# Operand-sum preparation for the two FFN matmuls moved to half-width tiles spread over the last output-projection block and the first FFN loop, with buffers rehoused to make room

A Trainium2 kernel in Tile, reviewed for correctness before it was run.

## The reference

~~~python
import math
import jax, jax.numpy as jnp
from jax import lax
import numpy as np
D_MODEL = 1024
BATCH = 1
SEQ = 2048
DEPTH = 1
D_MIX = 2 * D_MODEL
HEAD_DIM = 64
A_WIDTH = D_MIX // 4
A_HEADS = A_WIDTH // HEAD_DIM
B_WIDTH = D_MIX // 4
B_HEADS = B_WIDTH // HEAD_DIM
C_WIDTH = D_MIX // 2
C_HEADS = C_WIDTH // HEAD_DIM
CONV_A_WIDTH = 31
GMLP_CHUNK = 128
SSM_STATE = 128
SSM_GROUPS = 2
SSM_CONV = 4
SSD_CHUNK = 128
D_CONV_C = C_WIDTH + 2 * SSM_GROUPS * SSM_STATE
D_IN_PROJ = 2 * A_WIDTH + 2 * B_WIDTH + C_WIDTH + D_CONV_C + C_HEADS
D_FF = 4 * D_MODEL
EPS = 1e-5
kernel_name = "hybrid_conv_gmlp_ssd_trunk"
def rmsnorm(x, g):
    xf = x.astype(jnp.float32)
    y = xf * lax.rsqrt(jnp.mean(xf * xf, axis=-1, keepdims=True) + EPS)
    return (y * g.astype(jnp.float32)).astype(x.dtype)
def head_layernorm(x, g, b, n_heads):
    lead = x.shape[:-1]
    xf = x.astype(jnp.float32).reshape(*lead, n_heads, -1)
    mu = jnp.mean(xf, axis=-1, keepdims=True)
    xc = xf - mu
    var = jnp.mean(xc * xc, axis=-1, keepdims=True)
    y = (xc * lax.rsqrt(var + EPS)).reshape(*lead, -1)
    return (y * g.astype(jnp.float32) + b.astype(jnp.float32)).astype(x.dtype)
def causal_dwconv(x, w, b):
    k, c = w.shape
    y = lax.conv_general_dilated(
        x, w[:, None, :].astype(x.dtype), window_strides=(1,), padding=[(k - 1, 0)],
        dimension_numbers=("NWC", "WIO", "NWC"), feature_group_count=c)
    return y + b.astype(x.dtype)
def conformer_mixer(a_val, a_gate, conv_w, conv_b, ln_g, ln_b):
    h = a_val * jax.nn.sigmoid(a_gate)
    h = causal_dwconv(h, conv_w, conv_b)
    h = head_layernorm(h, ln_g, ln_b, A_HEADS)
    return jax.nn.silu(h)
def gmlp_mixer(u, v, ln_g, ln_b, w_s, b_s):
    u = jax.nn.gelu(u, approximate=False)
    v = jax.nn.gelu(v, approximate=False)
    v = head_layernorm(v, ln_g, ln_b, B_HEADS)
    bsz, s, _ = v.shape
    nc = s // GMLP_CHUNK
    v = v.reshape(bsz, nc, GMLP_CHUNK, B_HEADS, HEAD_DIM)
    mask = jnp.tril(jnp.ones((GMLP_CHUNK, GMLP_CHUNK), dtype=bool))
    w = jnp.where(mask, w_s, jnp.zeros_like(w_s))
    mix = jnp.einsum("hts,bcshp->bcthp", w, v) + b_s.T[:, :, None]
    return (u.reshape(v.shape) * mix).reshape(bsz, s, B_WIDTH)
def ssd_chunked(x, dt, A, B, C):
    bsz, s, h, p = x.shape
    g, n = B.shape[2], B.shape[3]
    hg = h // g
    nc = s // SSD_CHUNK
    l = SSD_CHUNK
    xc = (x * dt[..., None]).reshape(bsz, nc, l, g, hg, p)
    a_cs = jnp.cumsum((dt * A).reshape(bsz, nc, l, g, hg), axis=2)
    Bc = B.reshape(bsz, nc, l, g, n)
    Cc = C.reshape(bsz, nc, l, g, n)
    a_t = jnp.moveaxis(a_cs, 2, -1)
    seg = a_t[..., :, None] - a_t[..., None, :]
    mask = jnp.tril(jnp.ones((l, l), dtype=bool))
    L = jnp.exp(jnp.where(mask, seg, -jnp.inf))
    CB = jnp.einsum("bclgn,bcsgn->bcgls", Cc, Bc)
    y_diag = jnp.einsum("bcghls,bcsghp->bclghp", CB[:, :, :, None] * L, xc)
    decay_states = jnp.exp(a_cs[:, :, -1:] - a_cs)
    states = jnp.einsum("bclgn,bclghp->bcghpn", Bc, xc * decay_states[..., None])
    chunk_decay = jnp.exp(a_cs[:, :, -1])
    def step(carry, inp):
        st, dec = inp
        return carry * dec[..., None, None] + st, carry
    init = jnp.zeros((bsz, g, hg, p, n), x.dtype)
    _, prev = lax.scan(step, init, (jnp.moveaxis(states, 1, 0), jnp.moveaxis(chunk_decay, 1, 0)))
    prev = jnp.moveaxis(prev, 0, 1)
    y_off = jnp.einsum("bclgn,bcghpn->bclghp", Cc, prev) * jnp.exp(a_cs)[..., None]
    return (y_diag + y_off).reshape(bsz, s, h, p)
def mamba2_mixer(z, xbc, dt_raw, conv_w, conv_b, dt_bias, a_log, d_skip, norm_g):
    xbc = jax.nn.silu(causal_dwconv(xbc, conv_w, conv_b))
    xs, Bm, Cm = jnp.split(xbc, [C_WIDTH, C_WIDTH + SSM_GROUPS * SSM_STATE], axis=-1)
    bsz, s, _ = xs.shape
    xs = xs.astype(jnp.float32).reshape(bsz, s, C_HEADS, HEAD_DIM)
    Bm = Bm.astype(jnp.float32).reshape(bsz, s, SSM_GROUPS, SSM_STATE)
    Cm = Cm.astype(jnp.float32).reshape(bsz, s, SSM_GROUPS, SSM_STATE)
    dt = jax.nn.softplus(dt_raw.astype(jnp.float32) + dt_bias.astype(jnp.float32))
    A = -jnp.exp(a_log.astype(jnp.float32))
    y = ssd_chunked(xs, dt, A, Bm, Cm) + d_skip.astype(jnp.float32)[:, None] * xs
    y = y.reshape(bsz, s, C_WIDTH) * jax.nn.silu(z.astype(jnp.float32))
    yg = y.reshape(bsz, s, SSM_GROUPS, -1)
    yg = yg * lax.rsqrt(jnp.mean(yg * yg, axis=-1, keepdims=True) + EPS)
    y = yg.reshape(bsz, s, C_WIDTH) * norm_g.astype(jnp.float32)
    return y.astype(z.dtype)
def setup_inputs(seed: int = 0) -> dict:
    key = jax.random.key(seed)
    ks = jax.random.split(key, 24)
    f32 = jnp.float32
    def nrm(k, shape, scale):
        return jax.random.normal(k, shape, f32) * scale
    dt0 = jnp.exp(jax.random.uniform(ks[13], (DEPTH, C_HEADS), f32) * (math.log(0.1) - math.log(0.001)) + math.log(0.001))
    return {
        "x": nrm(ks[0], (BATCH, SEQ, D_MODEL), 1.0),
        "norm1_g": 1.0 + nrm(ks[1], (DEPTH, D_MODEL), 0.02),
        "w_in": nrm(ks[2], (DEPTH, D_MODEL, D_IN_PROJ), D_MODEL ** -0.5),
        "conv_a_w": nrm(ks[3], (DEPTH, CONV_A_WIDTH, A_WIDTH), CONV_A_WIDTH ** -0.5),
        "conv_a_b": nrm(ks[4], (DEPTH, A_WIDTH), 0.02),
        "ln_a_g": 1.0 + nrm(ks[5], (DEPTH, A_WIDTH), 0.02),
        "ln_a_b": nrm(ks[6], (DEPTH, A_WIDTH), 0.02),
        "ln_b_g": 1.0 + nrm(ks[7], (DEPTH, B_WIDTH), 0.02),
        "ln_b_b": nrm(ks[8], (DEPTH, B_WIDTH), 0.02),
        "w_spatial": nrm(ks[9], (DEPTH, B_HEADS, GMLP_CHUNK, GMLP_CHUNK), GMLP_CHUNK ** -0.5),
        "b_spatial": 1.0 + nrm(ks[10], (DEPTH, B_HEADS, GMLP_CHUNK), 0.1),
        "conv_c_w": nrm(ks[11], (DEPTH, SSM_CONV, D_CONV_C), SSM_CONV ** -0.5),
        "conv_c_b": nrm(ks[12], (DEPTH, D_CONV_C), 0.02),
        "dt_bias": dt0 + jnp.log(-jnp.expm1(-dt0)),
        "a_log": jnp.log(jax.random.uniform(ks[14], (DEPTH, C_HEADS), f32, 1.0, 16.0)),
        "d_skip": 1.0 + nrm(ks[15], (DEPTH, C_HEADS), 0.1),
        "norm_c_g": 1.0 + nrm(ks[16], (DEPTH, C_WIDTH), 0.02),
        "w_out": nrm(ks[17], (DEPTH, D_MIX, D_MODEL), D_MIX ** -0.5),
        "norm2_g": 1.0 + nrm(ks[18], (DEPTH, D_MODEL), 0.02),
        "w_ff1": nrm(ks[19], (DEPTH, D_MODEL, D_FF), D_MODEL ** -0.5),
        "w_ff2": nrm(ks[20], (DEPTH, D_FF, D_MODEL), D_FF ** -0.5),
        "final_g": 1.0 + nrm(ks[21], (D_MODEL,), 0.02),
    }
def reference(x, norm1_g, w_in, conv_a_w, conv_a_b, ln_a_g, ln_a_b, ln_b_g, ln_b_b,
              w_spatial, b_spatial, conv_c_w, conv_c_b, dt_bias, a_log, d_skip, norm_c_g,
              w_out, norm2_g, w_ff1, w_ff2, final_g):
    split_idx = [A_WIDTH, 2 * A_WIDTH, 2 * A_WIDTH + B_WIDTH, 2 * A_WIDTH + 2 * B_WIDTH,
                 2 * A_WIDTH + 2 * B_WIDTH + C_WIDTH, 2 * A_WIDTH + 2 * B_WIDTH + C_WIDTH + D_CONV_C]
    for i in range(DEPTH):
        h = rmsnorm(x, norm1_g[i])
        proj = h @ w_in[i]
        a_val, a_gate, b_u, b_v, z, xbc, dt_raw = jnp.split(proj, split_idx, axis=-1)
        ya = conformer_mixer(a_val, a_gate, conv_a_w[i], conv_a_b[i], ln_a_g[i], ln_a_b[i])
        yb = gmlp_mixer(b_u, b_v, ln_b_g[i], ln_b_b[i], w_spatial[i], b_spatial[i])
        yc = mamba2_mixer(z, xbc, dt_raw, conv_c_w[i], conv_c_b[i], dt_bias[i], a_log[i],
                          d_skip[i], norm_c_g[i])
        x = x + jnp.concatenate([ya, yb, yc], axis=-1) @ w_out[i]
        h = rmsnorm(x, norm2_g[i])
        x = x + jnp.square(jax.nn.relu(h @ w_ff1[i])) @ w_ff2[i]
    return rmsnorm(x, final_g)
_first_inputs = setup_inputs
def setup_inputs(seed=0):
    import zlib
    import numpy as np
    out = dict(_first_inputs(seed))
    spreads = {}
    factors = {'conv_a_b': 6.085,
     'ln_a_g': 8.0,
     'ln_a_b': 8.0,
     'ln_b_g': 8.0,
     'ln_b_b': 8.0,
     'conv_c_b': 3.49,
     'd_skip': 2.77,
     'norm_c_g': 5.148,
     'norm2_g': 3.688,
     'final_g': 2.755}
    for name, (base, spread) in spreads.items():
        noise = np.random.default_rng([zlib.crc32(name.encode()), seed]).standard_normal(out[name].shape)
        drawn = base * np.exp(spread * noise) if base else spread * noise
        out[name] = __import__('jax').numpy.asarray(drawn.astype(out[name].dtype))
    for name, factor in factors.items():
        out[name] = (out[name] * factor).astype(out[name].dtype)
    return out
_narrow_inputs = setup_inputs
def setup_inputs(seed=0):
    out = dict(_narrow_inputs(seed))
    wider = {'ln_a_g': 4.78,
     'ln_a_b': 4.78,
     'ln_b_g': 7.91,
     'ln_b_b': 8.15,
     'b_spatial': 8.88,
     'norm_c_g': 4.0,
     'final_g': 3.12}
    for name, times in wider.items():
        mean = out[name].mean()
        out[name] = (mean + times * (out[name] - mean)).astype(out[name].dtype)
    return out
_drawn_inputs = setup_inputs
def setup_inputs(seed=0):
    import zlib
    import numpy as np
    out = dict(_drawn_inputs(seed))
    spreads = {}
    factors = {}
    for name, (base, spread) in spreads.items():
        noise = np.random.default_rng([zlib.crc32(name.encode()), seed]).standard_normal(out[name].shape)
        drawn = base * np.exp(spread * noise) if base else spread * noise
        out[name] = __import__('jax').numpy.asarray(drawn.astype(out[name].dtype))
    for name, factor in factors.items():
        out[name] = (out[name] * factor).astype(out[name].dtype)
    return out
~~~

## The kernel before

This version passed the check below.

Parts that the change does not touch are left out, as marked.

~~~python
import contextlib
from contextlib import ExitStack
import concourse.bass as bass
import concourse.tile as tile
from concourse import mybir
from concourse.masks import make_identity
from concourse._compat import with_exitstack
F32 = mybir.dt.float32
F32R = mybir.dt.float32r
AF = mybir.ActivationFunctionType
ALU = mybir.AluOpType
PSUM = bass.MemoryType.PSUM
DRAM = bass.MemoryType.DRAM
P = 128
S = 2048
D = 1024
T = 1024
NHALF = S // T
NB = T // 512
KT = D // P
NCH = T // P
EPS = 1e-5
A_OFF, U_OFF, V_OFF, Z_OFF, X_OFF, DT_OFF = 0, 1024, 1536, 2048, 3072, 4608
TAPS_A = 31
TAPS_C = 4
FB = 2
ORDER = ("a0 x8 x10 d0 x0 x1 a1 x2 x3 z0 z1 z2 z3 s0 a2 x9 x11 x4 x5 z4 a3 x6 x7 b0 b1 z5 b2 b3 z6 z7 s1",) * NHALF
RAWB = 4
EVAC, PRI_S, PRI_L, PRI_X = 600, 60, 150, 300
LAG_S, LAG_A1, LAG_A2, LAG_B1, LAG_B2, LAG_N, LAG_DT, LAG_H = 3000, 12000, 5000, 1000, 5000, 5000, 20000, 4000
LAG_I, LAG_E, LAG_X = 16000, 6000, -6000
# ... lines 32 to 38 left out
):
# ... lines 40 to 43 left out
    def pool(stack, name, bufs=1, **kw):
        return stack.enter_context(tc.tile_pool(name=name, bufs=bufs, **kw))
    dram = pool(ctx, "dram", space=DRAM)
    y_d = [dram.tile([2 * D, T], F32, name=f"y_d{h}") for h in range(NHALF)]
    xbc_d = [dram.tile([1536, T], F32, name=f"xbc_d{h}") for h in range(NHALF)]
    zs_d = [dram.tile([D, T], F32, name=f"zs_d{h}") for h in range(NHALF)]
    acs_d = [dram.tile([P, P], F32, name=f"acs_d{h}") for h in range(NHALF)]
    x1_d = [dram.tile([T, D], F32, name=f"x1_d{h}") for h in range(NHALF)]
    h2_d = [dram.tile([D, T], F32, name=f"h2_d{h}") for h in range(NHALF)]
    const = pool(ctx, "const")
    opst = ctx.enter_context(ExitStack())
    opnd = pool(opst, "opnd", bufs=KT * NB, reuse_waits="tile")
    mixers = ctx.enter_context(ExitStack())
    constm = pool(mixers, "constm")
    ssd = pool(mixers, "ssd", bufs=2, reuse_waits="tile")
    ph2 = ctx.enter_context(ExitStack())
    wp = pool(ph2, "wp", bufs=2, side="right", reuse_waits="tile")
    ph1 = ctx.enter_context(ExitStack())
    cv = pool(ph1, "cv", bufs=2, side="right", reuse_waits="tile")
    psb_stack = ctx.enter_context(ExitStack())
    psb = pool(psb_stack, "psb", bufs=2, space=PSUM)
    psa_stack = ctx.enter_context(ExitStack())
    psa = pool(psa_stack, "psa", bufs=2, space=PSUM, side="right")
    def hi_lo(name):
        return (opnd.tile([P, 512], F32R, tag="hi", name=f"hi_{name}"),
                opnd.tile([P, 512], F32R, tag="lo", name=f"lo_{name}"))
    ident = const.tile([P, P], F32, name="ident")
    make_identity(nc, ident)
    mhalf = const.tile([P, 16], F32, name="mhalf")
    nc.vector.memset(mhalf, -0.5)
    vecs = const.tile([P, 56], F32, name="vecs")
    N1, N2, NG, CAB, LAG, LAB, LBG, LBB, CCB = 0, 8, 16, 24, 28, 32, 36, 40, 44
    tri = constm.tile([P, P], F32, name="tri")
# ... lines 77 to 79 left out
    ones = constm.tile([P, P], F32, name="ones")
    nc.vector.memset(ones, 1.0)
    cen = constm.tile([P, P], F32, name="cen")
# ... lines 83 to 86 left out
    avg512 = constm.tile([P, 2], F32, name="avg512")
    nc.vector.memset(avg512, 1.0 / 512)
    caw = constm.tile([P, TAPS_A * 4], F32, name="caw")
    ccw = constm.tile([P, TAPS_C * 12], F32, name="ccw")
    dsk = constm.tile([P, 8], F32, name="dsk")
    dtb = constm.tile([P, 16], F32, name="dtb")
    sel = constm.tile([P, 16], F32, name="sel")
# ... lines 94 to 96 left out
    negA = constm.tile([P, 16], F32, name="negA")
    bsp = constm.tile([P, 4, P], F32, name="bsp")
    wsT = constm.tile([P, 8, P], F32, name="wsT")
    def setup_load(rows):
        st = cv.tile([P, P], F32, tag="sm", name="st", bufs=3)
# ... lines 102 to 104 left out
    def setup_tr(st, n, dst):
        tp = psb.tile([P, 512], F32, tag="tr", name="tp")
# ... lines 107 to 110 left out
    def setup_rest():
# ... lines 112 to 120 left out
        dbc = cv.tile([P, 16], F32, tag="v8", name="dbc")
# ... lines 122 to 128 left out
        wsp = cv.tile([P, 8, P], F32, tag="aa", name="wsp", bufs=1)
# ... lines 130 to 138 left out
    def setup_spatial(wsp):
        yield clk.pe + 1500
        for q in range(2):
            tp = psb.tile([P, 512], F32, tag="tr", name="tpw")
# ... lines 143 to 146 left out
        for q in range(2):
            tp = psb.tile([P, 512], F32, tag="tr", name="tpr")
# ... lines 149 to 180 left out
    def finish(keys):
        while any(g[2] in keys for g in gens):
            clk.pe = max(clk.pe, min(g[0] for g in gens if g[2] in keys))
            pump()
    def spawn(gen, key):
        gens.append([clk.pe, gen, key])
    def evac():
        return tc.high_priority(offset=EVAC)
    def split_w(pl, src, nk, ncol, tag, name, rk, bufs=2, rbufs=2, rpl=None):
        hi = pl.tile([P, nk, ncol], F32R, tag=tag + "hi", name=f"whi_{name}", bufs=bufs)
        lo = pl.tile([P, nk, ncol], F32R, tag=tag + "lo", name=f"wlo_{name}", bufs=bufs)
        sv = src.rearrange("(k p) c -> p k c", p=P)
        with evac():
            for k0 in range(0, nk, rk):
                raw = (rpl or pl).tile([P, rk, ncol], F32, tag=tag + "raw", name=f"wraw_{name}_{k0}", bufs=rbufs)
# ... lines 196 to 210 left out
    def load_split(src, name, g=None):
        hi, lo = hi_lo(name)
        raw = const.tile([P, 512], F32, tag="raw", name=f"raw_{name}", bufs=RAWB)
# ... lines 214 to 223 left out
        return hi, lo
    def rstd_of(ss, n, scale, eps_first=True):
        nc.gpsimd.tensor_scalar(ss, ss, scale, EPS, op0=ALU.mult, op1=ALU.add)
        nc.gpsimd.tensor_tensor(ss, ss, mhalf[:, 0:n], op=ALU.pow)
# ... lines 228 to 231 left out
    ystat = constm.tile([P, NHALF * NCH * 2], F32, name="ystat")
    def ssd_load(h, c, g):
# ... lines 234 to 236 left out
        xch = ssd.tile([P, 6, P], F32, tag="xch", name=f"xch_{u}")
# ... lines 238 to 240 left out
        zs = ssd.tile([P, 4, P], F32, tag="zs", name=f"zs_{u}")
        nc.sync.dma_start(zs, zs_d[h].rearrange("(j p) t -> p j t", p=P)[:, 4 * g:4 * g + 4, tok])
        abc = ssd.tile([P, 8, P], F32, tag="abc", name=f"abc_{u}")
# ... lines 244 to 246 left out
    def ssd_s1(w, old):
# ... lines 248 to 251 left out
        tr = psb.tile([P, 512], F32, tag="tr", name=f"tr_{u}")
        nc.tensor.matmul(tr[:, 0:P], bT, cT, start=True, stop=True)
        nc.tensor.transpose(out=tr[:, P:2 * P], in_=bT, identity=ident)
        tx = psb.tile([P, 512], F32, tag="tr", name=f"tx_{u}")
# ... lines 256 to 260 left out
        cbm = ssd.tile([P, P], F32, tag="cbm", name=f"cbm_{u}")
        nc.vector.tensor_mul(cbm, tr[:, 0:P], tri)
        V(P)
        btok = ssd.tile([P, P], F32, tag="btok", name=f"btok_{u}")
        nc.scalar.copy(btok, tr[:, P:2 * P])
        A(P)
        xdt = ssd.tile([P, 512], F32, tag="xdt", name=f"xdt_{u}")
# ... lines 268 to 271 left out
        dec = ssd.tile([P, 16], F32, tag="dec", name=f"dec_{u}")
# ... lines 273 to 277 left out
        xdec = ssd.tile([P, 512], F32, tag="xdec", name=f"xdec_{u}", bufs=1)
# ... lines 279 to 281 left out
        e_t = ssd.tile([P, 8, P], F32, tag="e", name=f"e_{u}")
# ... lines 283 to 290 left out
        if not w["first"]:
            cx = ssd.tile([P, 4, P], F32, tag="cx", name=f"cx_{u}")
# ... lines 293 to 299 left out
    def ssd_s2(w):
        u, g, first, xdt, e_t, cx, xch = w["u"], w["g"], w["first"], w["xdt"], w["e"], w["cx"], w["xch"]
        if not first:
            op = psb.tile([P, 512], F32, tag="st", name=f"op_{u}", bufs=1)
# ... lines 304 to 310 left out
        yp = psb.tile([P, 512], F32, tag="y", name=f"yp_{u}", bufs=1)
# ... lines 312 to 317 left out
        y2 = ssd.tile([P, 4, P], F32, tag="y2", name=f"y2_{u}")
# ... lines 319 to 329 left out
        sq = ssd.tile([P, 4, P], F32, tag="sq", name=f"sq_{u}", bufs=1)
# ... lines 331 to 336 left out
    def ssd_state(w):
        u, g, first = w["u"], w["g"], w["first"]
        if not w["last"]:
            sp = psb.tile([P, 512], F32, tag="st", name=f"sp_{u}", bufs=1)
            nc.tensor.matmul(sp, w["btok"], w["xdec"], start=True, stop=True)
            clk.pe += 858
            if first:
                prev[g] = ssd.tile([P, 512], F32, tag=f"prev{g}", name=f"prev{g}", bufs=1)
# ... lines 345 to 359 left out
    def ssd_half(h, g):
# ... lines 361 to 364 left out
        for i in range(n + 2):
# ... lines 366 to 372 left out
            with tc.high_priority(offset=PRI_S):
                if i < n:
                    ssd_s1(ws[i], old)
                elif old is not None:
                    ssd_s3(old, psb.tile([P, 512], F32, tag="tr", name=f"vp_{old['u']}"))
# ... lines 378 to 380 left out
    halo_a = constm.tile([P, 4, TAPS_A - 1], F32, name="halo_a")
    halo_c = constm.tile([P, 12, TAPS_C - 1], F32, name="halo_c")
    nc.vector.memset(halo_a, 0.0)
    nc.vector.memset(halo_c, 0.0)
    def norm1_load(h, nb, where):
        xs = []
        ss = constm.tile([P, 4], F32, tag="ss", name=f"ss_{h}_{nb}", bufs=2)
        for i, (pl, tag, n, bufs) in enumerate(where):
            r0 = h * T + nb * 512 + i * P
            parts = []
            junk = cv.tile([P, D], mybir.dt.bfloat16, tag="junk", name=f"junk_{h}_{nb}_{i}", bufs=1)
            for c0 in range(0, D, n):
                xt = pl.tile([P, n], F32, tag=tag, name=f"xt_{h}_{nb}_{i}_{c0}", bufs=bufs)
# ... lines 394 to 396 left out
                else:
                    s2 = constm.tile([P, 1], F32, tag="ssb", name=f"ssb_{h}_{nb}_{i}")
# ... lines 399 to 408 left out
    def norm1_tr(hT, xs, nb):
        hT[nb] = []
        for k in range(KT):
# ... lines 412 to 414 left out
            tp = pl.tile([P, 512], F32, tag=tag, name="tpx")
# ... lines 416 to 425 left out
    def proj(hT, w, n):
# ... lines 427 to 429 left out
        ps = psa.tile([P, 512], F32, tag="mm", name="mm")
# ... lines 431 to 436 left out
        return ps
    def centred(src, name):
        with tc.high_priority(offset=PRI_L):
            return centred_(src, name)
    def centred_(src, name):
        pc = psa.tile([P, 512], F32, tag="ln", name=f"pc_{name}")
# ... lines 443 to 445 left out
        sq = cv.tile([P, 512], F32, tag="sq", name=f"sq_{name}")
        nc.scalar.activation(sq, pc, AF.Square)
        t = A(512)
        v8 = cv.tile([P, 8], F32, tag="v8", name=f"v8_{name}")
# ... lines 450 to 457 left out
    def gen_a(h, t, ht):
        while a_done[0] < 4 * h + t:
            yield clk.pe + 1000
        acc = cv.tile([P, T], F32, tag="aa", name=f"ca_{h}_{t}", bufs=1)
# ... lines 462 to 471 left out
        for n in range(NB):
# ... lines 473 to 476 left out
            tp = psa.tile([P, 512], F32, tag="ln", name=f"ta_{h}_{t}_{n}")
# ... lines 478 to 480 left out
            yt = cv.tile([P, 512], F32, tag="yt", name=f"ya_{h}_{t}_{n}")
# ... lines 482 to 485 left out
    def seg_a(h, hT, t):
# ... lines 487 to 489 left out
        ht = cv.tile([P, TAPS_A - 1 + T], F32, tag="ha", name=f"ht_{h}_{t}", bufs=2)
# ... lines 491 to 493 left out
        def gate(n):
            pg = proj(hT, wg, n)
            sgs[n] = cv.tile([P, 512], F32, tag="ev", name=f"sg_{h}_{t}_{n}", bufs=3)
# ... lines 497 to 521 left out
    def gen_b(h, t, n, gv, ug):
# ... lines 523 to 525 left out
        pm = psa.tile([P, 512], F32, tag="ln", name="pm")
# ... lines 527 to 532 left out
        yt = cv.tile([P, 512], F32, tag="yt", name=f"yb_{h}_{t}_{n}")
# ... lines 534 to 540 left out
    def seg_b(h, hT, t):
# ... lines 542 to 544 left out
        for n in range(NB):
            pv = proj(hT, w, n)
            gv = cv.tile([P, 512], F32, tag="gv", name=f"gv_{h}_{t}_{n}", bufs=2)
# ... lines 548 to 552 left out
        for n in range(NB):
            pu = proj(hT, w, n)
            ug = cv.tile([P, 512], F32, tag="ev", name=f"ug_{h}_{t}_{n}", bufs=3)
# ... lines 556 to 569 left out
    def seg_x(h, hT, j):
        w = getw()
        for n in range(NB):
            ps = proj(hT, w, n)
            if n == 0:
                cin = cv.tile([P, TAPS_C - 1 + T], F32, tag="big", name=f"cin_{h}_{j}", bufs=4)
                acc = cv.tile([P, T], F32, tag="big", name=f"cc_{h}_{j}", bufs=4)
# ... lines 577 to 587 left out
    def gen_dt(h, drs):
        yield clk.act + 1500
        td = psa.tile([P, 512], F32, tag="ln", name="td")
# ... lines 591 to 594 left out
        sp = constm.tile([P, P], F32, tag="sp", name=f"sp{h}", bufs=2)
        nc.vector.tensor_add(sp.rearrange("p (c h) -> p c h", h=16), td[:, 0:P].rearrange("p (c h) -> p c h", h=16),
                             dtb.unsqueeze(1).to_broadcast([P, 8, 16]))
        e = cv.tile([P, P], F32, tag="sm", name="e", bufs=3)
        nc.scalar.activation(e, sp, AF.Abs)
        nc.scalar.activation(e, e, AF.Exp, scale=-1.0)
        l = cv.tile([P, P], F32, tag="sm", name="l", bufs=3)
        q = cv.tile([P, P], F32, tag="sm", name="q", bufs=3)
# ... lines 603 to 605 left out
        dz = cv.tile([P, P], F32, tag="sm2", name="dz", bufs=1)
# ... lines 607 to 613 left out
        da = cv.tile([P, P], F32, tag="sm", name="da", bufs=3)
# ... lines 615 to 618 left out
        pa = psa.tile([P, 512], F32, tag="ln", name="pa")
        nc.tensor.matmul(pa[:, 0:P], tri, da, start=True, stop=True)
        acs = constm.tile([P, P], F32, tag="acs", name=f"acs{h}", bufs=2)
# ... lines 622 to 624 left out
        pt = psa.tile([P, 512], F32, tag="ln", name="pt")
        nc.tensor.transpose(out=pt[:, 0:P], in_=acs, identity=ident)
        aT = cv.tile([P, P], F32, tag="sm", name="aT", bufs=3)
# ... lines 628 to 630 left out
    def seg_dt(h, hT):
        w = getw()
        drs = []
        for n in range(NB):
            if n == 1:
                finish([("h", 1)])
            ps = psa.tile([P, 512], F32, tag="mm", name="mm")
# ... lines 638 to 644 left out
            dr = cv.tile([P, 512], F32, tag="ev", name=f"dr_{h}_{n}", bufs=3)
# ... lines 646 to 650 left out
    def seg_z(h, hT, j):
        w = getw()
        for n in range(NB):
            ps = proj(hT, w, n)
            if (h, j) == (NHALF - 1, 7):
                zt = ssd.tile([P, 512], F32, tag="e", name=f"zt_{h}_{j}_{n}")
            else:
                zt = cv.tile([P, 512], F32, tag="ev", name=f"zt_{h}_{j}_{n}", bufs=3)
# ... lines 659 to 662 left out
    ctx.enter_context(tc.manual_schedule(engines={mybir.EngineType.PE}))
    def wtile(h, off, t, nm):
        return split_w(wp, win[:, off + t * P:off + (t + 1) * P], KT, P, "w", f"{nm}{h}{t}", 4, 2, 3)
    steps = []
# ... lines 667 to 676 left out
    def prefetch():
        if wq:
            h, off, t, nm = wq.pop(0)
            if nm == "d":
                wd = wp.tile([P, KT, 32], F32, tag="whi", name=f"wdt{h}", bufs=2)
# ... lines 682 to 694 left out
    BIG = [(cv, "big", D, 4)] * 4
# ... lines 696 to 712 left out
    for i, (h, kind, t) in enumerate(steps):
# ... lines 714 to 730 left out
        else:
            finish([("x", h), ("s", h if t else h - 1)])
            spawn(ssd_half(h, t), ("s", h))
            if t == 1 and h + 1 < NHALF:
                finish([("h", 0)])
                spawn(norm1_tr(hTs[h + 1], xs2, 1), ("h", 1))
    finish([("a", 1), ("b", 1), ("x", 1)])
    ph1.close()
    wo = pool(ph2, "wo", bufs=2, side="right", reuse_waits="tile")
    ac = pool(ph2, "ac", bufs=2 * NCH, side="right", reuse_waits="tile")
    r2 = const.tile([P, NHALF * NCH], F32, name="r2")
    ssp = const.tile([P, NHALF * NCH, 4], F32, name="ssp")
    def gen_n2(h, c0, nq, acc):
        nc.sync.dma_start(x1_d[h][c0 * P:(c0 + 2) * P, nq * NQ:(nq + 1) * NQ].rearrange("(c p) d -> p c d", p=P), acc)
        yield clk.dve + LAG_N
        tp = psa.tile([P, 512], F32, tag="ln", name="tn2")
        for kk in range(2):
            for j in range(2):
                nc.tensor.transpose(out=tp[:, (kk * 2 + j) * P:(kk * 2 + j + 1) * P],
                                    in_=acc[:, j, kk * P:(kk + 1) * P], identity=ident)
        clk.pe += 430
        hs = wo.tile([P, 2, 2 * P], F32, tag="hs", name="hs", bufs=2)
        for kk in range(2):
            nc.scalar.activation(hs[:, kk, :], tp[:, kk * 2 * P:(kk + 1) * 2 * P], AF.Copy,
                                 scale=vecs[:, N2 + 2 * nq + kk:N2 + 2 * nq + kk + 1])
        A(512)
        nc.gpsimd.dma_start(h2_d[h].rearrange("(k p) t -> p k t", p=P)[:, 2 * nq:2 * nq + 2, c0 * P:(c0 + 2) * P],
                            hs)
        col = h * NCH + c0
        for j in range(2):
            junk = wo.tile([P, NQ], mybir.dt.bfloat16, tag="junk", name="junk2", bufs=2)
            nc.scalar.activation(junk, acc[:, j, :], AF.Square, accum_out=ssp[:, col + j, nq:nq + 1])
            A(NQ)
        if nq == 3:
            rr = r2[:, col:col + 2]
            nc.vector.reduce_sum(rr, ssp[:, col:col + 2, :], axis=mybir.AxisListType.X)
            nc.vector.tensor_scalar(rr, rr, 1.0 / D, EPS, op0=ALU.mult, op1=ALU.add)
            nc.vector.reciprocal(rr, rr)
    NQ = 256
    NF = 4 * D // P
    NP = 7
    NPAIR = NF // 2
    t_d = [dram.tile([4, D // 2, 512], F32, name=f"t_d{h}") for h in range(NHALF)]
    f_d = [dram.tile([NP, 2 * D, 512], F32, name=f"f_d{h}") for h in range(NHALF)]
    w2t_d = dram.tile([4, 2 * D, D // 2], F32, name="w2t_d")
    TI = {1: 0, 3: 1, 4: 2, 6: 3}
    def prep_x(h, ks=range(4)):
        for k in ks:
            b11, b12, b21, b22 = b = [const.tile([P, 512], F32, tag="raw", name=f"xb_{h}_{k}_{i}", bufs=RAWB)
                                      for i in range(4)]
            for r, (kk, th) in zip(b, ((k, 0), (k, 1), (k + 4, 0), (k + 4, 1))):
                nc.sync.dma_start(r, h2_d[h][kk * P:(kk + 1) * P, th * 512:th * 512 + 512])
            nc.gpsimd.tensor_sub(b11, b12, b11)
            nc.gpsimd.tensor_sub(b12, b22, b12)
            nc.gpsimd.tensor_sub(b22, b22, b11)
            nc.gpsimd.tensor_sub(b21, b21, b22)
            for i, r in ((1, b11), (2, b12), (0, b22), (3, b21)):
                nc.gpsimd.dma_start(t_d[h][i, k * P:(k + 1) * P, :], r)
    def split_to(raw, hi, lo):
        nc.scalar.copy(hi, raw)
        nc.vector.tensor_sub(lo, raw, hi.bitcast(F32))
    XS = {}
    def load_xi(h, q):
        pl, bufs = (opnd, KT * NB) if q < 4 else (xb[0], 12)
        out_ = []
        for k in range(4):
            hi = pl.tile([P, 512], F32R, tag="hi", name=f"xhi_{h}_{q}_{k}", bufs=bufs)
            lo = pl.tile([P, 512], F32R, tag="lo", name=f"xlo_{h}_{q}_{k}", bufs=bufs)
            raw = const.tile([P, 512], F32, tag="raw", name=f"xr_{h}_{q}_{k}", bufs=RAWB)
            if q in TI:
                src = t_d[h][TI[q], k * P:(k + 1) * P, :]
            else:
                kk, th = {0: (k, 0), 2: (k + 4, 0), 5: (k + 4, 1)}[q]
                src = h2_d[h][kk * P:(kk + 1) * P, th * 512:th * 512 + 512]
            with evac() if h == 0 else contextlib.nullcontext():
                nc.sync.dma_start(raw, src)
                split_to(raw, hi, lo)
            out_.append((hi, lo))
        XS[h, q] = out_
    WR, WS = {}, {}
    def load_w1(h, j):
        blk = {}
        for c in range(2):
            for kh in range(2):
                r = ffa.tile([P, 4, P], F32, tag="raw", name=f"w1_{h}_{j}_{c}{kh}", bufs=8)
                nc.sync.dma_start(r, wff1[kh * 512:kh * 512 + 512, (2 * j + c) * P:(2 * j + c + 1) * P].rearrange(
                    "(k p) c -> p k c", p=P))
                blk[c, kh] = r
        WR[h, j] = [blk[0, 0], None, blk[0, 1], None, blk[1, 0], None, blk[1, 1]]
    def sum_w1(h, j, q):
        w = WR[h, j]
        a11, a12, a21, a22 = w[0], w[2], w[4], w[6]
        if q == 1:
            w[3], w[1] = [ffa.tile([P, 4, P], F32, tag="s", name=f"ws{i}_{h}_{j}", bufs=4) for i in range(2)]
# ... lines 825 to 831 left out
    def split_w1(h, j, q):
        hi = ffa.tile([P, 4, P], F32R, tag="hi", name=f"w1hi_{h}_{j}_{q}", bufs=5)
        lo = ffa.tile([P, 4, P], F32R, tag="lo", name=f"w1lo_{h}_{j}_{q}", bufs=5)
        split_to(WR[h, j][q], hi, lo)
        WS[h, j, q] = (hi, lo)
    def mm3c(ps, pairs, start, stop=True):
        for i, ((lh, ll), (rh, rl)) in enumerate(pairs):
            last = stop and i == len(pairs) - 1
            nc.tensor.matmul(ps, lh, rh, start=start and i == 0, stop=False, skip_group_check=True)
            nc.tensor.matmul(ps, lh, rl, start=False, stop=False, skip_group_check=True)
            nc.tensor.matmul(ps, ll, rh, start=False, stop=last, skip_group_check=True)
            clk.pe += 3 * 227.0
    def load_wo(h, kb, nq):
        return [split_w((wp, wo)[q], wout[kb * D + q * 512:kb * D + (q + 1) * 512, nq * NQ:(nq + 1) * NQ], 4, NQ, "w",
                        f"o{h}{kb}{nq}{q}", 2, 2, 3, wp) for q in range(2)]
    ys = ynext[0]
    blocks = [(h, kb) for h in range(NHALF) for kb in range(2)]
    wq2 = [(h, kb, nq) for h, kb in blocks for nq in range(4)]
    wn = load_wo(*wq2.pop(0))
    ys[1] = load_y(0, 0, 1)
    accs = {}
    def load_x(h, nq):
        for c in range(0, NCH, 2):
            a = ac.tile([P, 2, NQ], F32, tag="acc", name=f"x1_{h}_{c}_{nq}")
            nc.sync.dma_start(a, x2[h * T + c * P:h * T + (c + 2) * P, nq * NQ:(nq + 1) * NQ].rearrange(
                "(c p) d -> p c d", p=P))
            accs[h, c, nq] = a
    load_x(0, 0)
    for bi, (h, kb) in enumerate(blocks):
        if kb == 1:
            yr = const.tile([P, 2 * NCH], F32, tag="yr", name=f"yr{h}", bufs=2)
            nc.vector.tensor_copy(yr, ystat[:, h * 2 * NCH:(h + 1) * 2 * NCH])
            rstd_of(yr, 2 * NCH, 1.0)
        if bi == len(blocks) - 1:
            mixers.close()
            psb_stack.close()
            ffst = ctx.enter_context(ExitStack())
            ffa = pool(ffst, "ffa", bufs=2, reuse_waits="tile")
            ps3 = pool(ctx, "ps3", bufs=4, space=PSUM, reuse_waits="tile")
            finish([("n", 0)])
        ynew = [None, None]
        def preload(n):
            if bi + 1 < len(blocks):
                h_, kb_ = blocks[bi + 1]
                if n == 0:
                    finish([("a", h_), ("b", h_)] if kb_ == 0 else [("s", h_)])
                ynew[n] = load_y(h_, kb_, n)
            else:
                for q in (2 * n, 2 * n + 1):
                    load_xi(0, q)
        for nq in range(4):
            w = wn
            if wq2:
                wn = load_wo(*wq2.pop(0))
            if kb == 0 and nq < 3:
                load_x(h, nq + 1)
            elif kb == 1 and nq == 2 and h + 1 < NHALF:
                load_x(h + 1, 0)
            def operands(k, c):
                y = ys[c // 4][k]
                ts = slice(c % 4 * P, c % 4 * P + P)
                return (y[0][:, ts], y[1][:, ts]), (w[k // 4][0][:, k % 4, :], w[k // 4][1][:, k % 4, :])
            for c0 in range(0, NCH, 2):
                if nq == 3 and c0 == 4:
                    preload(0)
                if bi == len(blocks) - 1 and nq < 2 and c0 % 4 == 0:
                    prep_x(0, (2 * nq + c0 // 4,))
                acc = accs[h, c0, nq]
                ps = psa.tile([P, 512], F32, tag="mm", name="mmo")
                if kb == 0:
                    mm3([[(ps[:, j * NQ:(j + 1) * NQ],) + operands(k, c0 + j) for j in range(2)]
                         for k in range(8)], 8)
                    with evac():
                        nc.vector.tensor_add(acc, acc, ps.rearrange("p (j n) -> p j n", n=NQ))
                    V(512)
                else:
                    ps1 = psa.tile([P, 512], F32, tag="mm", name="mmo1")
                    for g, pg in enumerate((ps, ps1)):
                        mm3([[(pg[:, j * NQ:(j + 1) * NQ],) + operands(4 * g + k, c0 + j) for j in range(2)]
                             for k in range(4)], 4)
                        for j in range(2):
                            c = c0 + j
                            with evac():
                                nc.vector.scalar_tensor_tensor(
# ... lines 916 to 918 left out
                            V(NQ)
                    spawn(gen_n2(h, c0, nq, acc), ("n", h))
        preload(1)
        ys = ynew
    GRP = 2
    LEADW, LEADS, LEAD1, LEADX, LEAD2, LEADB = 7, 5, 3, 12, 3, 16
    seq1 = [(h, g * GRP + i, q) for h in range(NHALF) for g in range(NPAIR // GRP) for q in range(NP)
            for i in range(GRP)]
    bank, st = {}, {}
    xb, fwp, ps4 = [], [], []
    def ahead1(n):
        for lead, f in ((LEADW, load_w1), (LEADS, sum_w1), (LEAD1, split_w1)):
            if 0 <= n + lead < len(seq1):
                h, j, q = seq1[n + lead]
                if f is not load_w1:
                    f(h, j, q)
                elif q == 0:
                    f(h, j)
        if 0 <= n + LEADX < len(seq1):
            h, j, q = seq1[n + LEADX]
            if h > 0 and j == 0:
                load_xi(h, q)
    def relu2(src, nm):
        f = fwp[0].tile([P, 512], F32, tag="ft", name=f"f_{nm}", bufs=7)
        r = fwp[0].tile([P, 512], F32, tag="r", name=f"r_{nm}", bufs=2)
        nc.scalar.activation(r, src, AF.Relu)
        nc.scalar.activation(f, r, AF.Square)
        return f
    def ff1(n):
        h, j, q = seq1[n]
        nm = f"{h}_{j}"
        if q in (0, 1, 4):
            pp, tag = (ps4[0], "mm2") if q == 4 else (ps3, "mm")
            bank[j, "ababcbc"[q]] = pp.tile([P, 512], F32, tag=tag, name=f"f1{q}_{nm}")
        ps = bank[j, "ababcbc"[q]]
        w = WS.pop((h, j, q))
        mm3c(ps, [((w[0][:, k, :], w[1][:, k, :]), XS[h, q][k]) for k in range(4)], q in (0, 1, 4))
        def acc(tag):
            st[j, tag] = ffa.tile([P, 512], F32, tag=tag, name=f"{tag}_{nm}", bufs=2)
            return st[j, tag]
        def store(i, t, eng):
            eng.dma_start(f_d[h][i, j * P:(j + 1) * P, :], t)
        def fsum(i):
            return fwp[0].tile([P, 512], F32, tag="fs", name=f"fs{i}_{nm}", bufs=6)
        with evac():
            if q == 0:
                nc.scalar.copy(acc("p1"), ps)
            elif q == 1:
                nc.vector.tensor_add(acc("u2"), st[j, "p1"], ps)
            elif q == 2:
                st[j, "f11"] = relu2(ps, "a" + nm)
            elif q == 3:
                nc.vector.tensor_add(acc("v"), st[j, "p1"], ps)
            else:
                t = st[j, ("v", "p1", "u2")[q - 4]]
                nc.vector.tensor_add(t, t, ps)
        if q == 2:
            store(0, st[j, "f11"], nc.scalar)
        elif q == 4:
            st[j, "f22"] = relu2(st[j, "v"], "b" + nm)
            store(6, st[j, "f22"], nc.scalar)
        elif q == 5:
            f11, f22, f21 = st[j, "f11"], st[j, "f22"], relu2(st[j, "p1"], "c" + nm)
            s1, s2 = fsum(0), fsum(1)
            nc.gpsimd.tensor_add(s1, f21, f22)
# ... lines 984 to 987 left out
            store(4, f21, nc.gpsimd)
            st[j, "s2"] = s2
        elif q == 6:
            f12 = relu2(st[j, "u2"], "d" + nm)
            store(2, f12, nc.scalar)
            s4 = fsum(3)
            nc.gpsimd.tensor_sub(s4, f12, st[j, "s2"])
            store(5, s4, nc.gpsimd)
    for n in range(-LEADW, 0):
        ahead1(n)
    xbs = ctx.enter_context(ExitStack())
    for n in range(len(seq1)):
        if n == 4:
            finish([("n", 0), ("n", 1)])
            ph2.close()
            psa_stack.close()
            xb.append(pool(xbs, "xb", bufs=12, side="right", reuse_waits="tile"))
            fwp.append(pool(xbs, "fw", bufs=2, side="right", reuse_waits="tile"))
            ps4.append(pool(ctx, "ps4", bufs=4, space=PSUM, side="right", reuse_waits="tile"))
            for q in (4, 5, 6):
                load_xi(0, q)
        ahead1(n)
        if n % (NP * GRP) == 6 and n // (NP * GRP) in (1, 2, 3, 4):
            prep_x(1, (n // (NP * GRP) - 1,))
        ff1(n)
    xbs.close()
    ffst.close()
    opst.close()
    f2p = pool(ctx, "f2p", reuse_waits="tile")
    ORDER2 = (0, 2, 1, 3, 5, 4, 6)
    seq2 = [(q, h, k) for q in ORDER2 for h in range(NHALF) for k in range(NPAIR)]
    LASTP = len(seq2) - NPAIR
    FA, WB = {}, {}
    def raw2(nm, src):
        r = f2p.tile([P, 512], F32, tag="wr", name=nm, bufs=6)
        nc.sync.dma_start(r, src)
        return r
    def w2_block(kh, dh, j, nm):
        return raw2(f"w2_{nm}_{kh}{dh}", wff2[(2 * j + kh) * P:(2 * j + kh + 1) * P, dh * 512:dh * 512 + 512])
    def split2(r, tag, nm, bufs, n=512):
        hi = f2p.tile([P, n], F32R, tag=tag + "hi", name=f"{tag}hi_{nm}", bufs=bufs)
        lo = f2p.tile([P, n], F32R, tag=tag + "lo", name=f"{tag}lo_{nm}", bufs=bufs)
        split_to(r, hi, lo)
        return hi, lo
    def load_f(u, c0=0, n=4):
        q, h, k = seq2[u]
        ra = const.tile([P, n * P], F32, tag="raw", name=f"fr_{u}_{c0}", bufs=RAWB)
        nc.sync.dma_start(ra, f_d[h][q, k * P:(k + 1) * P, c0 * P:(c0 + n) * P])
        FA[u, c0] = split2(ra, "fa", f"{u}_{c0}", 4, n * P)
    def load_w2(u):
        if u < len(seq2):
            q, h, k = seq2[u]
            if h == 0:
                if q in (0, 2, 5):
                    r = w2_block(*{0: (0, 0), 2: (1, 0), 5: (1, 1)}[q], k, f"{q}_{k}")
                else:
                    r = raw2(f"w2t_{q}_{k}", w2t_d[TI[q], k * P:(k + 1) * P, :])
                WB[q, k] = split2(r, "wb", f"{q}_{k}", 20)
    T_AT = {(0, 1): 1, (2, 0): 0, (1, 0): 2, (3, 0): 3}
    def t_sums(u):
        q, h, k = seq2[u]
        i = T_AT.get((q, h))
        if i is None:
            return
        nm, ks = f"t{i}_{k}", slice(k * P, (k + 1) * P)
        if i < 2:
            x = w2_block(int(i == 0), 1, k, nm)
            y = w2_block(0, 0, k, nm) if i else raw2(f"w2u{nm}", w2t_d[1, ks, :])
        else:
            x = w2_block(1, int(i == 2), k, nm)
            y = w2_block(0, 1, k, nm) if i == 2 else raw2(f"w2u{nm}", w2t_d[0, ks, :])
        t = f2p.tile([P, 512], F32, tag="ts", name=f"ts{nm}", bufs=2)
        nc.gpsimd.tensor_sub(t, x, y)
        nc.gpsimd.dma_start(w2t_d[i, ks, :], t)
    banks, acc2, ss, later = {}, {}, {}, []
    def x1_in(h, th, dh, c):
        t = f2p.tile([P, 512], F32, tag="xin", name=f"xin_{h}_{th}{dh}{c}", bufs=4)
        r0 = (th * 4 + c) * P
        nc.sync.dma_start(t, x1_d[h][r0:r0 + P, dh * 512:dh * 512 + 512])
        return t
    def r2_of(h, th, c):
        i = h * NCH + th * 4 + c
        return r2[:, i:i + 1]
    def residual(t, h, th, dh, c):
        nc.vector.scalar_tensor_tensor(t, t, r2_of(h, th, c), x1_in(h, th, dh, c), op0=ALU.mult, op1=ALU.add)
    def squares(t, h, th, dh, c):
        if (h, th, c) not in ss:
            ss[h, th, c] = f2p.tile([P, 2], F32, tag="ss3", name=f"ss_{h}_{th}{c}", bufs=16)
        junk = f2p.tile([P, 512], mybir.dt.bfloat16, tag="junk", name=f"junk_{h}_{th}{dh}{c}", bufs=2)
        nc.scalar.activation(junk, t, AF.Square, scale=D ** -0.5, accum_out=ss[h, th, c][:, dh:dh + 1])
    def final(h, th, c, halves):
        s_ = ss[h, th, c]
        nc.gpsimd.tensor_scalar(s_[:, 1:2], s_[:, 1:2], s_[:, 0:1], EPS, op0=ALU.add, op1=ALU.add)
        nc.gpsimd.tensor_tensor(s_[:, 1:2], s_[:, 1:2], mhalf[:, 0:1], op=ALU.pow)
        r0 = h * T + (th * 4 + c) * P
        for dh in (0, 1):
            o = halves[dh]
            nc.vector.scalar_tensor_tensor(o, o, s_[:, 1:2], fg[:, dh * 512:dh * 512 + 512],
                                           op0=ALU.mult, op1=ALU.mult)
            nc.sync.dma_start(out2[r0:r0 + P, dh * 512:dh * 512 + 512], o)
    def evict2(h, q, c):
        ps = banks[h][c]
        p1, u2, v, o = (acc2.get((t, h, c)) for t in ("p1", "u2", "v", "o"))
        def acc(tag):
            acc2[tag, h, c] = f2p.tile([P, 512], F32, tag="acc2", name=f"{tag}2_{h}_{c}", bufs=32)
            return acc2[tag, h, c]
        with evac():
            if q == 0:
                nc.scalar.copy(acc("p1"), ps)
            elif q == 2:
                nc.vector.scalar_tensor_tensor(acc("o"), ps, r2_of(h, 0, c), x1_in(h, 0, 0, c),
                                               op0=ALU.mult, op1=ALU.add)
            elif q == 1:
                nc.vector.tensor_add(acc("u2"), p1, ps)
            elif q == 3:
                nc.vector.tensor_add(acc("v"), p1, ps)
            else:
                t, th = ((v, 1), (p1, 0), (u2, 1))[q - 4]
                nc.vector.scalar_tensor_tensor(t, ps, r2_of(h, th, c), t, op0=ALU.mult, op1=ALU.add)
        def rest():
            if q == 1:
                residual(acc2["u2", h, c], h, 1, 0, c)
            elif q == 2:
                squares(acc2["o", h, c], h, 0, 0, c)
            elif q == 3:
                residual(acc2["v", h, c], h, 1, 1, c)
                residual(p1, h, 0, 1, c)
            elif q == 4:
                squares(v, h, 1, 1, c)
            elif q == 5:
                squares(p1, h, 0, 1, c)
                final(h, 0, c, (o, p1))
            elif q == 6:
                squares(u2, h, 1, 0, c)
                final(h, 1, c, (u2, v))
        later.append(rest)
    fg = f2p.tile([P, D], F32, name="fg", bufs=1)
    for u in range(LEAD2):
        load_f(u)
    for u in range(LEADB):
        if u < 4:
            load_w2(u)
    nc.sync.dma_start(fg, final_g.partition_broadcast(P))
    for u in range(LASTP):
        q, h, k = seq2[u]
        if u + LEAD2 < LASTP:
            load_f(u + LEAD2)
        if u < NPAIR:
            if u + 4 < NPAIR:
                load_w2(u + 4)
        else:
            load_w2(u + LEADB)
        t_sums(u)
        if k % 3 == 2 and later:
            later.pop(0)()
        if k == 0 and q in (0, 1, 4):
            pp, tag = (ps4[0], "mm2") if h else (ps3, "mm")
            banks[h] = [pp.tile([P, 512], F32, tag=tag, name=f"f2{q}_{h}_{c}") for c in range(4)]
        ah, al = FA.pop((u, 0))
        for c in range(4):
            ts = slice(c * P, c * P + P)
            mm3c(banks[h][c], [((ah[:, ts], al[:, ts]), WB[q, k])], k == 0 and q in (0, 1, 4), k == NPAIR - 1)
        if k == NPAIR - 1:
            for c in range(4):
                evict2(h, q, c)
    last = [(LASTP + k, c0) for c0 in (0, 2) for k in range(NPAIR)]
    for u, c0 in last[:LEAD2]:
        load_f(u, c0, 2)
    for i, (u, c0) in enumerate(last):
        if i + LEAD2 < len(last):
            load_f(*last[i + LEAD2], 2)
        if i % 3 == 2 and later:
            later.pop(0)()
        q, h, k = seq2[u]
        ah, al = FA.pop((u, c0))
        for c in range(2):
            ts = slice(c * P, c * P + P)
            mm3c(banks[h][c0 + c], [((ah[:, ts], al[:, ts]), WB[q, k])], False, k == NPAIR - 1)
        if k == NPAIR - 1:
            for c in range(2):
                evict2(h, q, c0 + c)
    while later:
        later.pop(0)()
_INS = ['x', 'norm1_g', 'w_in', 'conv_a_w', 'conv_a_b', 'ln_a_g', 'ln_a_b', 'ln_b_g', 'ln_b_b',
        'w_spatial', 'b_spatial', 'conv_c_w', 'conv_c_b', 'dt_bias', 'a_log', 'd_skip', 'norm_c_g',
        'w_out', 'norm2_g', 'w_ff1', 'w_ff2', 'final_g']
_OUTS = [((1, S, D), 'float32')]
def kernel(**inputs):
# ... lines 1176 to 1182 left out
    for name in _INS:
        a = _np.ascontiguousarray(inputs[name])
        arrays[f"in_{name}_dram"] = a
        args.append(nc.dram_tensor(f"in_{name}_dram", a.shape, _mybir.dt.from_np(a.dtype), kind="ExternalInput").ap())
    for i, (shape, dtype) in enumerate(_OUTS):
        dt = _mybir.dt.from_np(_np.dtype(dtype))
        args.append(nc.dram_tensor(f"out_{i}_dram", shape, dt, kind="ExternalOutput").ap())
# ... lines 1190 to 1195 left out
~~~

## The change

The sums of operand blocks that the seven-product FFN matmuls need are now built by one routine, for the activations (`t_d`) and for `w_ff2` (`w2t_d`). A work list `PREP` is drained one half-width piece at a time: `prep_load` fetches four blocks into one tile, and `prep_sum` forms the sums in place on GpSimd and stores all four with one DMA. Pieces run in the last output-projection block and between FF1 steps, so the second FFN matmul no longer builds weight sums with `t_sums`. Space comes from making `relu2` work in place and moving the `v` accumulator to the `fw` pool.

~~~diff
--- before.py
+++ after.py
@@ -768,25 +768,41 @@
             nc.vector.reciprocal(rr, rr)
     NQ = 256
     NF = 4 * D // P
     NP = 7
+    PREP = [(0, k, c) for k in range(4) for c in (0, 256)] + [("w", k, c) for k in range(4) for c in (0, 256)]
+    PREP += [(1, k, c) for k in range(4) for c in (0, 256)] + [("w", k, c) for k in range(4, 16) for c in (0, 256)]
+    prepq = [0, 0]
+    def prep(load):
+        n, m = prepq
+        if n > m:
+            prep_sum(PREP[m])
+            prepq[1] += 1
+        if load and n < len(PREP):
+            prep_load(PREP[n])
+            prepq[0] += 1
     NPAIR = NF // 2
     t_d = [dram.tile([4, D // 2, 512], F32, name=f"t_d{h}") for h in range(NHALF)]
     f_d = [dram.tile([NP, 2 * D, 512], F32, name=f"f_d{h}") for h in range(NHALF)]
     w2t_d = dram.tile([4, 2 * D, D // 2], F32, name="w2t_d")
-    TI = {1: 0, 3: 1, 4: 2, 6: 3}
-    def prep_x(h, ks=range(4)):
-        for k in ks:
-            b11, b12, b21, b22 = b = [const.tile([P, 512], F32, tag="raw", name=f"xb_{h}_{k}_{i}", bufs=RAWB)
-                                      for i in range(4)]
-            for r, (kk, th) in zip(b, ((k, 0), (k, 1), (k + 4, 0), (k + 4, 1))):
-                nc.sync.dma_start(r, h2_d[h][kk * P:(kk + 1) * P, th * 512:th * 512 + 512])
-            nc.gpsimd.tensor_sub(b11, b12, b11)
-            nc.gpsimd.tensor_sub(b12, b22, b12)
-            nc.gpsimd.tensor_sub(b22, b22, b11)
-            nc.gpsimd.tensor_sub(b21, b21, b22)
-            for i, r in ((1, b11), (2, b12), (0, b22), (3, b21)):
-                nc.gpsimd.dma_start(t_d[h][i, k * P:(k + 1) * P, :], r)
+    TI = {3: 0, 4: 1, 6: 2, 1: 3}
+    prp, prt = [], {}
+    def prep_load(key):
+        x, k, c = key
+        t = prt[key] = prp[0].tile([P, 4, 256], F32, tag="pr", name=f"pr_{x}_{k}{c}", bufs=1)
+        for j in range(2):
+            src = (wff2[(2 * k + j) * P:(2 * k + j + 1) * P, :] if x == "w" else
+                   h2_d[x][(4 * j + k) * P:(4 * j + k + 1) * P, :])
+            nc.sync.dma_start(t[:, 2 * j:2 * j + 2, :], src.rearrange("p (i n) -> p i n", n=512)[:, :, c:c + 256])
+    def prep_sum(key):
+        x, k, c = key
+        t = prt.pop(key)
+        b11, b12, b21, b22 = (t[:, i, :] for i in range(4))
+        nc.gpsimd.tensor_sub(b11, b12, b11)
+        nc.gpsimd.tensor_sub(b12, b22, b12)
+        nc.gpsimd.tensor_sub(b22, b22, b11)
+        nc.gpsimd.tensor_sub(b21, b21, b22)
+        nc.gpsimd.dma_start((w2t_d if x == "w" else t_d[x])[:, k * P:(k + 1) * P, c:c + 256].rearrange("i p n -> p i n"), t)
     def split_to(raw, hi, lo):
         nc.scalar.copy(hi, raw)
         nc.vector.tensor_sub(lo, raw, hi.bitcast(F32))
     XS = {}
@@ -866,8 +882,9 @@
             mixers.close()
             psb_stack.close()
             ffst = ctx.enter_context(ExitStack())
             ffa = pool(ffst, "ffa", bufs=2, reuse_waits="tile")
+            prp.append(pool(ffst, "prp", reuse_waits="tile"))
             ps3 = pool(ctx, "ps3", bufs=4, space=PSUM, reuse_waits="tile")
             finish([("n", 0)])
         ynew = [None, None]
         def preload(n):
@@ -893,10 +910,10 @@
                 return (y[0][:, ts], y[1][:, ts]), (w[k // 4][0][:, k % 4, :], w[k // 4][1][:, k % 4, :])
             for c0 in range(0, NCH, 2):
                 if nq == 3 and c0 == 4:
                     preload(0)
-                if bi == len(blocks) - 1 and nq < 2 and c0 % 4 == 0:
-                    prep_x(0, (2 * nq + c0 // 4,))
+                if bi == len(blocks) - 1:
+                    prep(True)
                 acc = accs[h, c0, nq]
                 ps = psa.tile([P, 512], F32, tag="mm", name="mmo")
                 if kb == 0:
                     mm3([[(ps[:, j * NQ:(j + 1) * NQ],) + operands(k, c0 + j) for j in range(2)]
@@ -939,11 +956,10 @@
             if h > 0 and j == 0:
                 load_xi(h, q)
     def relu2(src, nm):
         f = fwp[0].tile([P, 512], F32, tag="ft", name=f"f_{nm}", bufs=7)
-        r = fwp[0].tile([P, 512], F32, tag="r", name=f"r_{nm}", bufs=2)
-        nc.scalar.activation(r, src, AF.Relu)
-        nc.scalar.activation(f, r, AF.Square)
+        nc.scalar.activation(f, src, AF.Relu)
+        nc.scalar.activation(f, f, AF.Square)
         return f
     def ff1(n):
         h, j, q = seq1[n]
         nm = f"{h}_{j}"
@@ -953,9 +969,9 @@
         ps = bank[j, "ababcbc"[q]]
         w = WS.pop((h, j, q))
         mm3c(ps, [((w[0][:, k, :], w[1][:, k, :]), XS[h, q][k]) for k in range(4)], q in (0, 1, 4))
         def acc(tag):
-            st[j, tag] = ffa.tile([P, 512], F32, tag=tag, name=f"{tag}_{nm}", bufs=2)
+            st[j, tag] = (fwp[0] if tag == "v" else ffa).tile([P, 512], F32, tag=tag, name=f"{tag}_{nm}", bufs=2)
             return st[j, tag]
         def store(i, t, eng):
             eng.dma_start(f_d[h][i, j * P:(j + 1) * P, :], t)
         def fsum(i):
@@ -1006,10 +1022,12 @@
             ps4.append(pool(ctx, "ps4", bufs=4, space=PSUM, side="right", reuse_waits="tile"))
             for q in (4, 5, 6):
                 load_xi(0, q)
         ahead1(n)
-        if n % (NP * GRP) == 6 and n // (NP * GRP) in (1, 2, 3, 4):
-            prep_x(1, (n // (NP * GRP) - 1,))
+        if n % NP == 4:
+            prep(False)
+        elif n > 4 and n % NP == 1:
+            prep(True)
         ff1(n)
     xbs.close()
     ffst.close()
     opst.close()
@@ -1042,24 +1060,8 @@
                     r = w2_block(*{0: (0, 0), 2: (1, 0), 5: (1, 1)}[q], k, f"{q}_{k}")
                 else:
                     r = raw2(f"w2t_{q}_{k}", w2t_d[TI[q], k * P:(k + 1) * P, :])
                 WB[q, k] = split2(r, "wb", f"{q}_{k}", 20)
-    T_AT = {(0, 1): 1, (2, 0): 0, (1, 0): 2, (3, 0): 3}
-    def t_sums(u):
-        q, h, k = seq2[u]
-        i = T_AT.get((q, h))
-        if i is None:
-            return
-        nm, ks = f"t{i}_{k}", slice(k * P, (k + 1) * P)
-        if i < 2:
-            x = w2_block(int(i == 0), 1, k, nm)
-            y = w2_block(0, 0, k, nm) if i else raw2(f"w2u{nm}", w2t_d[1, ks, :])
-        else:
-            x = w2_block(1, int(i == 2), k, nm)
-            y = w2_block(0, 1, k, nm) if i == 2 else raw2(f"w2u{nm}", w2t_d[0, ks, :])
-        t = f2p.tile([P, 512], F32, tag="ts", name=f"ts{nm}", bufs=2)
-        nc.gpsimd.tensor_sub(t, x, y)
-        nc.gpsimd.dma_start(w2t_d[i, ks, :], t)
     banks, acc2, ss, later = {}, {}, {}, []
     def x1_in(h, th, dh, c):
         t = f2p.tile([P, 512], F32, tag="xin", name=f"xin_{h}_{th}{dh}{c}", bufs=4)
         r0 = (th * 4 + c) * P
@@ -1136,9 +1138,8 @@
             if u + 4 < NPAIR:
                 load_w2(u + 4)
         else:
             load_w2(u + LEADB)
-        t_sums(u)
         if k % 3 == 2 and later:
             later.pop(0)()
         if k == 0 and q in (0, 1, 4):
             pp, tag = (ps4[0], "mm2") if h else (ps3, "mm")
~~~

## The check

The check is the build for the chip, then a run in the instruction-level simulator with its race detector on. The run must end, and the outputs must be finite and agree with the reference within bounds. The ways it can end:

A. it passes
B. a data race: two accesses to the same memory (SBUF, PSUM or DRAM) that nothing orders, a PSUM bank conflict among them
C. a semaphore race: a wait that different increments can meet, or an increment or clear that is not ordered with a wait and can change what the wait sees
D. deadlock or hang: instructions wait on each other for ever, whether the build finds the cycle, the simulator stops, or the run times out
E. NaN or inf turns up in an output or on the way
F. wrong values: finite, but they differ from the reference by more than the check allows
G. a read of memory that was never written or still holds another tile's data, or an access out of bounds
H. the build refuses the kernel: no space, an operand or instruction that the hardware rules do not allow, or a check of the builder such as low-precision accumulation
I. the chip stops the program with an error

## The review, before the run

**Layout of the sums.** The tile order is b11, b12, b21, b22.
- After the four subtractions, slot 0 holds B12-B11 (q=3), slot 1 holds B22-B12 (q=4), slot 2 holds B21 minus the new b22 (q=6), and slot 3 holds B22-B12+B11 (q=1).
- `TI = {3: 0, 4: 1, 6: 2, 1: 3}` agrees.
- For `"w"`, `(2 * k + j) * P` selects kh=j and the 512-column split selects dh. The results equal the four removed `t_sums` cases. Safe.

**Slot reuse.** Tag `"pr"` has `bufs=1`. `prep` always sums piece m before loading piece n, so at most one tile is outstanding. The next load waits for the previous tile's store, which depends on nothing later. No slot cycle.

**Ordering of inputs.**
- `h2_d[0]` is complete because `finish([("n", 0)])` runs when the last block starts.
- `h2_d[1]` is complete from n=4, and its first piece is loaded at n=8.
- The x=0 sums are issued by the ninth call (nq=2, c0=0), before `preload(0)` at nq=3.
- The x=1 sums end at n=60, while `load_xi(1, q)` starts at n=100.
- Tile orders these DRAM accesses. Safe.

**Space.** `ffa` loses `v` (2 x 2 KiB) and `prp` adds one 4 KiB tile. `fw` loses `r` (4 KiB) and gains `v` (4 KiB). `f2p` loses `ts`. The totals are equal or smaller.

**Use of `fwp[0]`.** The first `acc("v")` comes at q=3, n=6, and the pool exists from n=4. Safe.

**In-place `relu2`.** Both activations have the same access pattern on the same engine, and Tile orders them. Safe.

**DMA and engines.** The GpSimd operands are all in SBUF. Each DMA moves 1 KiB runs with partitions as the leading dimension. PSUM use is unchanged.

**Count of pieces against calls.** This deserves the least trust.
- `PREP` holds 8 pieces for x=0, 8 for w with k 0..3, 8 for x=1 and 24 for w with k 4..15. That is 48.
- The last block calls `prep(True)` once per `c0`. With NCH=8 there are 4 values of `c0` and 4 of `nq`, so 16 calls load PREP[0..15] and sum 0..14.
- `seq1` has 2 x 8 x 7 x 2 = 224 steps.
- `n % NP == 4` gives 32 calls of `prep(False)`, which only sum. The first one, at n=4, clears PREP[15].
- `elif n > 4 and n % NP == 1` excludes n=1 and fires at n=8, 15, ..., 218. That is 31 calls, not 32.
- Loads total 16 + 31 = 47, so PREP[46] is the last one loaded and is summed at n=221.
- PREP[47] = `("w", 15, 256)` is neither loaded nor summed. No drain follows the loop: `xbs.close()` and `ffst.close()` come directly after it.

So `w2t_d[:, 1920:2048, 256:512]` is never written in any of its four planes. The code that used to write it, `t_sums`, is gone.

`load_w2` still reads `w2t_d[TI[q], k * P:(k + 1) * P, :]` for k=15 at q = 1, 3, 4 and 6. The first read is for q=1, and half of each row is unwritten DRAM. The simulator fills such memory with NaN.

If the read itself is not stopped, `split2` turns the NaN into `WB[1, 15]`. It then enters columns 256..511 of every FF2 bank and the `u2` accumulators. The row statistic in `final` would spread it over whole output rows. Finite wrong numbers are therefore unlikely.

The root event is a read of memory never written. The remaining doubt is whether the tool names that read or the NaN that follows it.

Chances: A 2%, B 2%, C 1%, D 1%, E 40%, F 2%, G 50%, H 2%, I 0%.

Forecast: G

## The result

The version produced NaN or inf.

~~~text
NonfiniteError: w2t_d_8405 has 32768 nan elements, 50%
~~~

## The repair

A later version passed the same check. Against the failing version:

~~~diff
--- before.py
+++ after.py
@@ -763,20 +763,20 @@
             A(NQ)
         if nq == 3:
             rr = r2[:, col:col + 2]
             nc.vector.reduce_sum(rr, ssp[:, col:col + 2, :], axis=mybir.AxisListType.X)
             nc.vector.tensor_scalar(rr, rr, 1.0 / D, EPS, op0=ALU.mult, op1=ALU.add)
             nc.vector.reciprocal(rr, rr)
     NQ = 256
     NF = 4 * D // P
     NP = 7
-    PREP = [(0, k, c) for k in range(4) for c in (0, 256)] + [("w", k, c) for k in range(4) for c in (0, 256)]
-    PREP += [(1, k, c) for k in range(4) for c in (0, 256)] + [("w", k, c) for k in range(4, 16) for c in (0, 256)]
+    PREP = [(0, k, c) for k in range(4) for c in (0, 256)] + [("w", k, c) for k in range(5) for c in (0, 256)]
+    PREP += [(1, k, c) for k in range(4) for c in (0, 256)] + [("w", k, c) for k in range(5, 16) for c in (0, 256)]
     prepq = [0, 0]
     def prep(load):
         n, m = prepq
         if n > m:
             prep_sum(PREP[m])
             prepq[1] += 1
         if load and n < len(PREP):
             prep_load(PREP[n])
             prepq[0] += 1
@@ -1019,19 +1019,19 @@
             psa_stack.close()
             xb.append(pool(xbs, "xb", bufs=12, side="right", reuse_waits="tile"))
             fwp.append(pool(xbs, "fw", bufs=2, side="right", reuse_waits="tile"))
             ps4.append(pool(ctx, "ps4", bufs=4, space=PSUM, side="right", reuse_waits="tile"))
             for q in (4, 5, 6):
                 load_xi(0, q)
         ahead1(n)
         if n % NP == 4:
             prep(False)
-        elif n > 4 and n % NP == 1:
+        elif n % NP == 1:
             prep(True)
         ff1(n)
     xbs.close()
     ffst.close()
     opst.close()
     f2p = pool(ctx, "f2p", reuse_waits="tile")
     ORDER2 = (0, 2, 1, 3, 5, 4, 6)
     seq2 = [(q, h, k) for q in ORDER2 for h in range(NHALF) for k in range(NPAIR)]
     LASTP = len(seq2) - NPAIR
~~~

## Which parts matter

Each of these was run through the same check:

- only the part of the repair at lines 772 to 773 (from `PREP = [(0, k, c) for k in range(4) for c in (0, 256)] + [("w", k, c) `) of the failing version: produced NaN or inf, as before
- only the part of the repair at lines 1028 to 1028 (from `elif n > 4 and n % NP == 1:`) of the failing version: passed the check

## Why

**The fault.** Two facts disagree: the length of `PREP` and the number of times `prep(True)` is called.

`PREP` has 8 pieces for x=0, 8 for the weights with k 0 to 3, 8 for x=1 and 24 for the weights with k 4 to 15. That makes 48.

In the last output-projection block, `prep(True)` runs once per `c0`. With `NCH` = 8 there are four values of `c0` and four of `nq`, so 16 calls. They load PREP[0] to PREP[15] and sum PREP[0] to PREP[14].

The FF1 loop has 2 x 8 x 7 x 2 = 224 steps, or 32 periods of `NP` = 7. The branch `elif n > 4 and n % NP == 1:` refuses n=1 and fires at n = 8, 15, ..., 218, which is 31 times. Loads therefore total 47.

The sums at `n % NP == 4` keep pace and add no load; the one at n=221 handles PREP[46]. PREP[47], which is `("w", 15, 256)`, is never loaded or summed. No drain follows the loop. `t_sums`, the former writer of these sums, was removed in the same change.

**How the message comes about.** `w2t_d[:, 1920:2048, 256:512]` stays unwritten, and the simulator fills such memory with NaN. `load_w2` reads `w2t_d[TI[q], k * P:(k + 1) * P, :]`, a block of 128 x 512 = 65536 elements. For k=15 the half from column 256 on is unwritten: 128 x 256 = 32768 elements, or 50%. Those are the two numbers in the message. A count over the whole tensor would be out of 4 x 2048 x 512 elements, so the 50% refers to one such block.

In code order the first such read is for q=1, h=0, k=15. That is index 79 of `seq2`, requested at u=63 because `LEADB` is 16.

**The repair.** The line `elif n % NP == 1:` admits n=1. There are then 32 loading calls, 16 + 32 = 48 loads, and PREP[47] is loaded at n=218 and summed at n=221. Run alone, this line passed. It is a cure: the missing piece is now computed and stored.

The reordering of `PREP` keeps 48 pieces and the same last piece. Run alone, it still produced NaN, as the count requires, so it has nothing to do with this fault.

Its effect is on what n=1 loads. With the old list, PREP[16] is `(1, 0, 0)`, a read of `h2_d[1]` before the `finish([("n", 0), ("n", 1)])` at n=4. With the new list it is `("w", 4, 0)`, and the x=1 pieces start at n=15.

The run with line 1028 alone passed using the old list. In that build the stores of `h2_d[1]` needed by `(1, 0, 0)` were thus already emitted by n=1. That piece needs rows written by `gen_n2` at nq=0 and nq=2, all spawned before nq=3 begins. Whether this holds under other lags is not shown. The reordering removes the dependence on it.

**Not settled.** The message does not say which of the four k=15 reads was caught, nor at which instruction.

## On a chip

Yes, it would do harm: `w2t_d[:, 1920:2048, 256:512]` would hold whatever was in DRAM, and `load_w2` would feed it to the second FFN matmul as weight sums. By the code that corrupts the output: the sums reach `p1`, `u2` and `v`, and `final`, which applies one row statistic to both column halves, carries the error into the rest of each row. Nothing shown says what those bytes would contain or that the chip would report anything.

## The review in hindsight

The review found the cause exactly but chose G, while the result is E. The deciding step was counting calls against pieces: "That is 31 calls, not 32", then "PREP[47] = `("w", 15, 256)` is neither loaded nor summed". It also named the reads at k=15 and said that half of each row was unwritten, which is the 50% in the message.

The step that went wrong is the choice of letter. "The root event is a read of memory never written." is true, but the review took the tool's naming of that read as more likely than its naming of the NaN. Its own text already held the better pointer: "The simulator fills such memory with NaN." In this run the part of the DRAM tile that no instruction wrote was read as memory full of NaN, and what the tool named was the non-finite data.

The review weighed this, giving E 40% against G 50%. Its remark about the sums spreading through `final` was sound as consequence, though the message names `w2t_d`, upstream of that.

## What to carry to other kernels

When work is drained from a list by calls scattered over loops, count the calls that load against the length of the list, with every guard such as `n > 4` taken into account, and check that the last piece is also finished. If nothing drains the rest after the loop, one call too few leaves a region unwritten. When the same change removes the old writer of a buffer, check that the new writer covers every index that its readers use. A guard that skips an early trip may be keeping a read behind its producer, so when it is lifted, look at which piece that trip now handles.
